# A change to a kernel

A Trainium2 kernel in Tile. Each change is traced through the code before it is run; then its result is given, and at the end why.

## The inputs

From the reference program:

~~~python
D_MODEL = 1024
BATCH = 1
SEQ = 512
DEPTH = 2
N_A = DEPTH // 2
N_B = DEPTH - N_A
HG_HEADS = 8
HG_EXPAND = 128
HG_FDIM = HG_HEADS * HG_EXPAND
HG_HEAD_V = D_MODEL // HG_HEADS
HG_CHUNK = 64
DA_HEADS = 8
DA_HEAD_DIM = D_MODEL // (2 * DA_HEADS)
DA_V_DIM = 2 * DA_HEAD_DIM
DA_QDIM = DA_HEADS * 2 * DA_HEAD_DIM
DA_VDIM_TOTAL = DA_HEADS * DA_V_DIM
Q_BLOCK = 128
REL_BUCKETS = 32
REL_MAX_DIST = 128
D_FF = 2816
CONV_W = 3
EPS = 1e-6
kernel_name = 'yoco_hgrn2_diffattn_convffn'
_drawn_inputs = setup_inputs
def setup_inputs(seed: int = 0) -> dict:
    key = jax.random.key(seed)
    ks = jax.random.split(key, 22)
    def nrm(k, shape, scale):
        return jax.random.normal(k, shape, jnp.float32) * scale
    def gain(k, shape):
        return 1.0 + nrm(k, shape, 0.02)
    D = D_MODEL
    return {
        'x': nrm(ks[0], (BATCH, SEQ, D), 1.0),
        'a_w_in': nrm(ks[1], (N_A, D, 3 * HG_FDIM + HG_HEADS * HG_HEAD_V), D ** -0.5),
        'a_w_out': nrm(ks[2], (N_A, HG_HEADS * HG_HEAD_V, D), (HG_HEADS * HG_HEAD_V) ** -0.5),
        'a_gnorm': gain(ks[3], (N_A, HG_HEADS * HG_HEAD_V)),
        'a_lb_logits': nrm(ks[4], (N_A + 1, HG_FDIM), 0.5),
        'b_w_q': nrm(ks[5], (N_B, D, DA_QDIM), D ** -0.5),
        'b_w_o': nrm(ks[6], (N_B, DA_VDIM_TOTAL, D), DA_VDIM_TOTAL ** -0.5),
        'b_lam_q1': nrm(ks[7], (N_B, DA_HEAD_DIM), 0.1),
        'b_lam_k1': nrm(ks[8], (N_B, DA_HEAD_DIM), 0.1),
        'b_lam_q2': nrm(ks[9], (N_B, DA_HEAD_DIM), 0.1),
        'b_lam_k2': nrm(ks[10], (N_B, DA_HEAD_DIM), 0.1),
        'b_subln': gain(ks[11], (N_B, DA_V_DIM)),
        'kv_norm': gain(ks[12], (D,)),
        'kv_w': nrm(ks[13], (D, DA_QDIM + DA_VDIM_TOTAL), D ** -0.5),
        'rel_table': nrm(ks[14], (REL_BUCKETS, DA_HEADS), 0.5),
        'norm_mix': gain(ks[15], (DEPTH, D)),
        'norm_ffn': gain(ks[16], (DEPTH, D)),
        'ffn_w_up': nrm(ks[17], (DEPTH, D, 2 * D_FF), D ** -0.5),
        'ffn_conv_w': nrm(ks[18], (DEPTH, CONV_W, 2 * D_FF), CONV_W ** -0.5),
        'ffn_conv_b': nrm(ks[19], (DEPTH, 2 * D_FF), 0.02),
        'ffn_w_down': nrm(ks[20], (DEPTH, D_FF, D), D_FF ** -0.5),
        'final_norm': gain(ks[21], (D,)),
    }
def setup_inputs(seed=0):
    import zlib
    import numpy as np
    out = dict(_drawn_inputs(seed))
    spreads = {}
    factors = {'a_gnorm': 4.178,
     'b_lam_k1': 24.272,
     'b_lam_q2': 21.912,
     'b_lam_k2': 33.955,
     'b_subln': 24.53,
     'kv_norm': 4.083,
     'norm_ffn': 2.907,
     'final_norm': 7.537,
     'b_lam_q1': 8.0,
     'ffn_conv_b': 2.777}
    for name, (base, spread) in spreads.items():
        noise = np.random.default_rng([zlib.crc32(name.encode()), seed]).standard_normal(out[name].shape)
        drawn = base * np.exp(spread * noise) if base else spread * noise
        out[name] = __import__('jax').numpy.asarray(drawn.astype(out[name].dtype))
    for name, factor in factors.items():
        out[name] = (out[name] * factor).astype(out[name].dtype)
    return out
~~~

## The kernel

This version passes the check below. Parts that the changes do not touch are left out, as marked.

~~~python
import math
from contextlib import ExitStack
import numpy as np
import concourse.bass as bass
import concourse.tile as tile
from concourse import mybir
from concourse._compat import with_exitstack
F32 = mybir.dt.float32
F32R = mybir.dt.float32r
I32 = mybir.dt.int32
AF = mybir.ActivationFunctionType
ALU = mybir.AluOpType
AX = mybir.AxisListType
PSUM = bass.MemoryType.PSUM
P = 128
T = 512
D = 1024
KD = D // P
NH = 8
DFF = 2816
KF = DFF // P
EPS = 1e-6
KB, QB = 6, 3
class Trunk:
    def __init__(self, tc, a, o):
        self.tc, self.nc, self.a, self.o = tc, tc.nc, a, o
    def enter(self, ctx):
        tc = self.tc
        self.cp = ctx.enter_context(tc.tile_pool(name="const", bufs=1))
        self.wp = ctx.enter_context(tc.tile_pool(name="weights", bufs=3))
        self.xp = ctx.enter_context(tc.tile_pool(name="xsplit", bufs=2 * KD))
        self.sp = ctx.enter_context(tc.tile_pool(name="small", bufs=2))
        self.dp = ctx.enter_context(tc.tile_pool(name="scratch", bufs=1, space=bass.MemoryType.DRAM))
    def const(self, shape, name, src=None, dt=F32):
        t = self.cp.tile(shape, dt, tag=name, name=name)
        if src is not None:
            self.nc.sync.dma_start(t, src)
        return t
    def split(self, x, hi, lo, gain=None):
        nc = self.nc
        if gain is None:
            i = nc.scalar.copy(hi, x)
            j = nc.vector.tensor_tensor(lo, x, hi.bitcast(F32), ALU.subtract)
        else:
            i = nc.scalar.activation(hi, x, AF.Identity, scale=gain)
            j = nc.vector.scalar_tensor_tensor(lo, x, gain, hi.bitcast(F32), ALU.mult, ALU.subtract)
        self.last = (i.ins, j.ins)
    def x_split(self, n, g, pool=None):
        pool = pool or self.xp
        g = None if g is None else self.gain(g, n)
        hi = pool.tile([P, T], F32R, tag="xs", name=f"xh{n}", bufs=2 * KD)
        lo = pool.tile([P, T], F32R, tag="xs", name=f"xl{n}", bufs=2 * KD)
        self.split(self.x[n], hi, lo, g)
        return hi, lo
    def weights(self, src, width=1024, gain=None, k0=0, cols=P):
        st = self.wp.tile([P, 1024], F32, tag="wst", name="wst", bufs=3)
        self.nc.sync.dma_start(st[:, :width], src)
        return self.weight_parts(st, width, gain, k0, cols)
    def weight_tiles(self):
        return (self.wp.tile([P, 1024], F32R, tag="whi", name="whi"),
                self.wp.tile([P, 1024], F32R, tag="wlo", name="wlo"))
    def weight_parts(self, st, width=1024, gain=None, k0=0, cols=P):
        hi, lo = self.weight_tiles()
        if gain is None:
            self.split(st[:, :width], hi[:, :width], lo[:, :width])
        else:
            for k in range(width // cols):
                c = slice(k * cols, (k + 1) * cols)
                self.split(st[:, c], hi[:, c], lo[:, c], self.gain(gain, k0 + k))
        return hi, lo
    def mm3(self, out, s, m, start, stop):
        mm = self.nc.tensor.matmul
        mm(out, s[0], m[0], start=start, stop=False)
        mm(out, s[0], m[1], start=False, stop=False)
        mm(out, s[1], m[0], start=False, stop=stop)
    def banks(self, ctx, name, **tags):
        self.ps = ctx.enter_context(self.tc.tile_pool(name=f"ps_{name}", bufs=1, space=PSUM, reuse_waits="tile"))
        self.tags = tags
    def bank(self, tag="mm"):
        n, size = self.tags[tag]
        return self.ps.tile([P, size * T], F32, tag=tag, name=tag, bufs=n)
    def proj(self, ps, w, xs, ks, first=0, last=KD - 1):
        hi, lo = w[0], w[1]
        for k in ks:
            j = k - w[2] if len(w) > 2 else k
            c = slice(j * P, (j + 1) * P)
            self.mm3(ps, (hi[:, c], lo[:, c]), xs[k], k == first, k == last)
    def proj_first(self, items, xs, last, between=()):
        for n, (ps, w) in enumerate(items):
            self.proj(ps, w, xs, range(last))
            if n < len(between):
                between[n]()
        for ps, w in items:
            self.proj(ps, w, xs, [last])
    def norm_steps(self, acc, name, tag):
        got = []
        return (lambda: got.append(self.sums(acc, tag)),
                lambda: got.append(self.rstd(got[0], name, tag))), got
    def sq_add(self, acc, x, first):
        nc = self.nc
        if first:
            nc.scalar.activation(acc, x, AF.Square)
        else:
            sq = self.sp.tile([P, T], F32, tag="sq", name="sq", bufs=2)
            nc.scalar.activation(sq, x, AF.Square)
            nc.vector.tensor_tensor(acc, acc, sq, ALU.add)
    def rsqrt(self, out, ms, n):
        v, sp = self.nc.vector, self.sp
        def tmp(dt=F32):
            return sp.tile([P, 4], dt, tag="rs", name="rs", bufs=6)[:, :n]
        i = tmp(I32)
        v.tensor_scalar(i, ms.bitcast(I32), -0.5, float(0x5F3759DF), ALU.mult, ALU.add)
        r = i.bitcast(F32)
        for step in range(3):
            t, u, rn = tmp(), tmp(), out if step == 2 else tmp()
            v.scalar_tensor_tensor(t, r, -0.5, ms, ALU.mult, ALU.mult)
            v.tensor_tensor(u, t, r, ALU.mult)
            v.scalar_tensor_tensor(rn, u, 1.5, r, ALU.add, ALU.mult)
            r = rn
    def sums(self, acc, tag, chunks=range(4)):
        ss = self.bank(tag)
        for c in chunks:
            self.nc.tensor.matmul(ss[:, c:c + 1], acc[:, c * P:(c + 1) * P], self.ones[:, 0:1], start=True, stop=True)
        return ss
    def rstd(self, ss, name, tag, n=D):
        nc, sp = self.nc, self.sp
        ms = sp.tile([P, 4], F32, tag="rms", name=f"rms_{name}")
        nc.vector.tensor_scalar(ms, ss[:, 0:4], 1.0 / n, EPS, ALU.mult, ALU.add)
        rc = sp.tile([P, 4], F32, tag="rcol", name=f"rcol_{name}")
        self.rsqrt(rc, ms, 4)
        dg = sp.tile([P, 4, P], F32, tag="rdiag", name=f"rdiag_{name}", bufs=1)
# ... lines 132 to 135 left out
        rb = sp.tile([P, T], F32, tag="rbc", name=f"rbc_{name}")
        nc.scalar.copy(rb, rb_ps)
        return rb, rc
    def setup(self):
        nc, a = self.nc, self.a
        nc.scalar.preload_act_table_set("sigmoid_and_others")
        self.gains = self.cp.tile([P, 7, KD], F32, tag="gains", name="gains")
        nc.scalar.dma_start(self.gains, a["gains"])
        self.x = [self.const([P, T], f"x{n}") for n in range(KD)]
        self.ones = self.const([P, P], "ones")
        nc.gpsimd.memset(self.ones, 1.0)
    def setup_rest(self):
        nc, a = self.nc, self.a
        pk = self.cp.tile([P, 497], F32, tag="pack", name="pack")
        nc.scalar.dma_start(pk, a["pack"])
        self.ident = pk[:, 0:128]
        self.lbl = pk[:, 128:144].rearrange("p (r h) -> p r h", r=2)
        self.cw = pk[:, 144:408].rearrange("p (l i n) -> p l i n", l=2, i=3)
        self.cb = pk[:, 408:496].rearrange("p (l n) -> p l n", l=2)
        self.subg = pk[:, 496:497]
        self.mask = self.cp.tile([P, 144], I32, tag="mask", name="mask")
        nc.scalar.dma_start(self.mask, a["c_mask"])
    def gain(self, which, n):
        return self.gains[:, which, n:n + 1]
    def hgrn(self, start, xs, acc, on_tile):
        tc, nc, a, sp = self.tc, self.nc, self.a, self.sp
        v, s = nc.vector, nc.scalar
        with ExitStack() as ctx:
            hp = ctx.enter_context(tc.tile_pool(name="hgrn", bufs=1))
# ... lines 165 to 175 left out
            dl = hp.tile([P, NH], F32, tag="dl", name="dl")
            v.tensor_tensor(dl, self.lbl[:, 0], self.lbl[:, 1], ALU.subtract)
            lb = hp.tile([P, NH], F32, tag="lb", name="lb")
            om = hp.tile([P, NH], F32, tag="om", name="om")
            s.activation(lb, dl, AF.Sigmoid)
            s.activation(om, dl, AF.Sigmoid, scale=-1.0)
            scd = [hp.tile([P, 4, P], F32, tag=f"scd{i}", name=f"scd{i}") for i in range(2)]
            sd = [hp.tile([P, 4, 32], F32, tag=f"sd{i}", name=f"sd{i}") for i in range(2)]
            for t in scd + sd:
                nc.gpsimd.memset(t, 0.0)
            oacc = hp.tile([P, T], F32, tag="oacc", name="oacc")
            ys = [(hp.tile([P, T], F32R, tag=f"yh{h}", name=f"yh{h}"),
                   hp.tile([P, T], F32R, tag=f"yl{h}", name=f"yl{h}")) for h in range(NH)]
            def big(tag, name, bufs):
                return hp.tile([P, T], F32, tag=tag, name=name, bufs=bufs)
            def project(n):
                w = self.weights(a["w_fqg"][n])
                ps = self.bank("mm")
                self.proj(ps, w, xs, range(KD))
                return ps
            def values(qt):
                ws = [self.weights(a["w_i"][qt, hf]) for hf in range(2)]
                vt = hp.tile([P, 4, 256], F32, tag="vt", name="vt", bufs=2)
                for j in range(4):
                    ps = self.bank("mm")
                    tk = slice(j * P, (j + 1) * P)
                    for k in range(KD):
                        hi, lo = ws[k // 4]
                        c = slice((k % 4) * 256, (k % 4) * 256 + 256)
                        self.mm3(ps[:, :256], (xs[k][0][:, tk], xs[k][1][:, tk]), (hi[:, c], lo[:, c]),
                                 k == 0, k == KD - 1)
                    s.activation(vt[:, j], ps[:, :256], AF.Identity, scale=rc[:, j:j + 1])
                return vt
            def prep(h, f_ps, q_ps):
# ... lines 210 to 215 left out
                F = big("F", "F", 1)
# ... lines 217 to 223 left out
                r1 = hp.tile([P, 10, P], F32, tag="r1", name="r1", bufs=2)
# ... lines 225 to 232 left out
                suf = hp.tile([P, 2, P], F32, tag="suf", name="suf")
                tot = hp.tile([P, P], F32, tag="tot", name="tot")
# ... lines 235 to 243 left out
                r2 = hp.tile([P, 7, 32, 4], F32, tag="r2", name="r2", bufs=1)
# ... lines 245 to 252 left out
                su2 = hp.tile([P, 2, 32], F32, tag="su2", name="su2")
                tot16 = hp.tile([P, 32], F32, tag="tot16", name="tot16")
# ... lines 255 to 269 left out
                while b < 128:
# ... lines 271 to 279 left out
                    tn = hp.tile([P, n], F32, tag=f"tot{2 * b}", name=f"tot{2 * b}")
# ... lines 281 to 284 left out
            def intra(h, vt, r1, r2, qs, ks, tt):
# ... lines 286 to 300 left out
                for u in range(8):
                    c, g = u // 2, u % 2
                    mm(pb[64 * g:64 * g + 32, 64 + c * 32:96 + c * 32], ks[32][:, 64 * u:64 * u + 32],
                       qs[32][:, 64 * u + 32:64 * u + 64], start=True, stop=True, tile_position=(0, 64 * g))
                for c in range(4):
                    mm(pb[0:64, 192 + c * 64:256 + c * 64], ks[64][:, P * c:P * c + 64],
                       qs[64][:, P * c + 64:P * c + 128], start=True, stop=True, tile_position=(0, 0))
                ch = lambda t, c: t[:, c * P:(c + 1) * P]
                vh = lambda j: vt[:, j, (h % 2) * P:(h % 2 + 1) * P]
                q128, k128 = qs[128], ks[128]
                pk = self.bank("at")
                for c in range(3):
                    nc.tensor.transpose(ch(pk, c), ch(k128, c), self.ident)
                kt = hp.tile([P, 3 * P], F32, tag="kt", name="kt")
                s.copy(kt, pk[:, 0:3 * P])
                pv = self.bank("at")
                for c in range(3):
                    mm(ch(pv, c), ch(kt, c), vh(c), start=True, stop=True)
                S = hp.tile([P, 3, P], F32, tag="S", name="S")
                s.copy(S[:, 0], ch(pv, 0))
                for c in (1, 2):
                    v.scalar_tensor_tensor(S[:, c], S[:, c - 1], tt[:, c:c + 1], ch(pv, c), ALU.mult, ALU.add)
                sdt, sct = sd[h % 2], scd[h % 2]
                pav = pa.rearrange("p (c x) -> p c x", c=4)
# ... lines 325 to 331 left out
                def put(dst, m, src):
                    m = m.unsqueeze(1).broadcast_to([P, 4] + list(m.shape)[1:])
                    v.copy_predicated(dst, m, src)
                put(sdv[:, :, 0:4], m1[:, 0:4], p1[:, :, 0:4])
# ... lines 336 to 338 left out
                for n in range(2):
                    put(sd16[:, :, 1:4, n], m2[:, 0:3, n], p2[:, :, 0:3, n])
                    put(sd16[:, :, 2:4, n], m2[:, 3:5, n], p2[:, :, 3:5, n])
                    put(sd16[:, :, 3, n], m2[:, 5, n], p2[:, :, 5, n])
                m16 = mk[:, 128:144].unsqueeze(1).broadcast_to([P, 4, 16])
                v.copy_predicated(sdt[:, :, 16:32], m16, pb[:, 0:64].rearrange("p (c o) -> p c o", c=4))
                for g in range(4):
                    row = slice(32 * g, 32 * g + 32)
                    s.copy(sct[row, :, 32 * g:32 * g + 32], sdt[row])
                for g in range(2):
                    row = slice(64 * g, 64 * g + 32)
                    s.copy(sct[row, :, 64 * g + 32:64 * g + 64],
                           pb[row, 64:192].rearrange("p (c o) -> p c o", c=4))
                s.copy(sct[0:64, :, 64:128], pb[0:64, 192:448].rearrange("p (c o) -> p c o", c=4))
                po = self.bank("at")
                for j in range(4):
                    mm(ch(po, j), vh(j), sct[:, j], start=True, stop=(j == 0))
                    if j:
                        mm(ch(po, j), S[:, j - 1], ch(q128, j), start=False, stop=True)
                return po
            def gate(h, g_ps):
                ge, sg = big("tmp", "ge", 4), big("tmp", "sg", 4)
                v.tensor_tensor(ge, g_ps, rb, ALU.mult)
                s.activation(sg, ge, AF.Sigmoid)
                gg = big("gg", "gg", 2)
                v.tensor_tensor(gg, ge, sg, ALU.mult)
                return gg
            def keep(h, po):
                o = big("o", "o", 2)
                self.sq_add(oacc, po, h == 0)
                s.copy(o, po)
                return o
            def readout(h, o, gg):
                y = big("tmp", "y", 4)
                v.scalar_tensor_tensor(y, o, self.gain(6, h), gg, ALU.mult, ALU.mult)
                self.split(y, *ys[h])
            vt, pr, o = {}, {}, {}
            for h in range(NH):
                if h:
                    f_ps, q_ps = project(3 * h), project(3 * h + 1)
                pr[h] = prep(h, f_ps, q_ps)
                if h % 2 == 0:
                    vt[h // 2] = values(h // 2)
                if h:
                    o[h - 1] = keep(h - 1, intra(h - 1, vt[(h - 1) // 2], *pr.pop(h - 1)))
                if h > 1:
                    readout(h - 2, o[h - 2], gate(h - 2, project(3 * h - 4)))
                if h == 2:
                    self.bias_vector()
            gg = [gate(h, project(3 * h + 2)) for h in (NH - 2, NH - 1)]
            readout(NH - 2, o[NH - 2], gg[0])
            o[NH - 1] = keep(NH - 1, intra(NH - 1, vt[3], *pr.pop(NH - 1)))
            readout(NH - 1, o[NH - 1], gg[1])
            steps, got = self.norm_steps(oacc, "o", "at")
            self.residual(a["w_ao"], ys, KD, on_tile, lambda: got[1][0], True, between=steps,
                          extra=[self.bank("at") for _ in range(2)])
    def residual(self, w_src, ys, kt, on_tile, rb=None, late=False, extra=(), between=(), final=None):
        v = self.nc.vector
        def finish(n, ps):
            if rb is not None:
                t = self.sp.tile([P, T], F32, tag="res", name="res", bufs=1)
                v.tensor_tensor(t, ps, rb(), ALU.mult)
                v.tensor_tensor(self.x[n], self.x[n], t, ALU.add)
            else:
                v.tensor_tensor(self.x[n], self.x[n], ps, ALU.add)
            on_tile(n)
        n0 = 0
        if late:
            n0 = 3
            banks = (list(extra) + [self.bank() for _ in range(n0)])[:n0]
            items = [(banks[n], self.weights(w_src[n])) for n in range(n0)]
            self.proj_first(items, ys, kt - 1, between)
            for n in range(n0):
                finish(n, items[n][0])
        for n in range(n0, KD):
            if final is not None and n == KD - 1:
                self.last_tile(w_src[n], ys, kt, *final)
                break
            ps = self.bank()
            for k0 in range(0, kt, 8):
                wd = min(8, kt - k0)
                w = self.weights(w_src[n, :, k0 * P:(k0 + wd) * P], wd * P) + (k0,)
                self.proj(ps, w, ys, range(k0, k0 + wd), 0, kt - 1)
            finish(n, ps)
    def last_tile(self, w_src, ys, kt, acc, out):
        nc, v, sp = self.nc, self.nc.vector, self.sp
        ws = []
        for k0 in range(0, kt, 8):
            wd = min(8, kt - k0)
            ws.append(self.weights(w_src[:, k0 * P:(k0 + wd) * P], wd * P))
        x = self.x[KD - 1]
        def product(ps, half, ks):
            t = slice(half * 256, half * 256 + 256)
            for k in ks:
                hi, lo = ws[k // 8]
                c = slice(k % 8 * P, k % 8 * P + P)
                self.mm3(ps[:, :256], (hi[:, c], lo[:, c]), (ys[k][0][:, t], ys[k][1][:, t]), k == 0, k == kt - 1)
        def squares(ps, half):
            t = slice(half * 256, half * 256 + 256)
            v.tensor_tensor(x[:, t], x[:, t], ps[:, :256], ALU.add)
            sq = sp.tile([P, T], F32, tag="sq", name="sq", bufs=2)
            nc.scalar.activation(sq[:, t], x[:, t], AF.Square)
            v.tensor_tensor(acc[:, t], acc[:, t], sq[:, t], ALU.add)
        def factor(half):
            ss = self.sums(acc, "mm", (2 * half, 2 * half + 1))
            ms = sp.tile([P, 4], F32, tag="rms", name="rms_fin")
            v.tensor_scalar(ms[:, :2], ss[:, 2 * half:2 * half + 2], 1.0 / D, EPS, ALU.mult, ALU.add)
            rc = sp.tile([P, 4], F32, tag="rcol", name="rcol_fin")
            self.rsqrt(rc[:, :2], ms[:, :2], 2)
            dg = sp.tile([P, 4, P], F32, tag="rdiag", name="rdiag_fin", bufs=1)
            for c in range(2):
                v.tensor_scalar(dg[:, c], self.ident, rc[:, c:c + 1], None, ALU.mult)
            return dg
        def finish(half, dg):
            t = slice(half * 256, half * 256 + 256)
            rb_ps = self.bank()
            nc.tensor.matmul(rb_ps[:, :256], self.ones, dg[:, 0:2].rearrange("p c t -> p (c t)"), start=True, stop=True)
            rb = sp.tile([P, T], F32, tag="rbc", name="rbc_fin")
            nc.scalar.copy(rb[:, :256], rb_ps[:, :256])
            for n0 in range(0, KD, 2):
                y = self.xp.tile([P, 2, 256], F32, tag="xs", name="fin", bufs=2 * KD)
                for n in (n0, n0 + 1):
                    if n in (3, 6):
                        g = self.xp.tile([P, T], F32, tag="xs", name="fing", bufs=2 * KD)
                        nc.scalar.activation(g[:, :256], self.x[n][:, t], AF.Identity, scale=self.gain(5, n))
                        nc.gpsimd.tensor_tensor(y[:, n - n0], g[:, :256], rb[:, :256], ALU.mult)
                    else:
                        v.scalar_tensor_tensor(y[:, n - n0], self.x[n][:, t], self.gain(5, n), rb_ps[:, :256],
                                               ALU.mult, ALU.mult)
                (nc.sync if n0 % 4 else nc.scalar).dma_start(
                    out[n0:n0 + 2, :, t].rearrange("n p t -> p n t"), y)
        first, second = self.bank(), self.bank()
        product(first, 0, range(kt))
        squares(first, 0)
        product(second, 1, range(8))
        dg = factor(0)
        product(second, 1, range(8, kt))
        finish(0, dg)
        squares(second, 1)
        finish(1, factor(1))
    def ffn(self, layer, xs, acc, on_tile, final=None):
        tc, nc, a = self.tc, self.nc, self.a
        v, s = nc.vector, nc.scalar
        with ExitStack() as ctx:
            fp = ctx.enter_context(tc.tile_pool(name=f"ffn{layer}", bufs=1, reuse_waits="tile"))
            self.banks(ctx, f"ffn{layer}", mm=(8, 1))
            us = [fp.tile([P, T + 2], F32, tag=f"u{i}", name=f"u{i}") for i in range(3)]
            for u in us:
                nc.gpsimd.memset(u[:, 0:2], 0.0)
            hid = [(fp.tile([P, T], F32R, tag=f"hh{j}", name=f"hh{j}"),
                    fp.tile([P, T], F32R, tag=f"hl{j}", name=f"hl{j}")) for j in range(KF)]
            count = 0
            def conv(ps, n):
                nonlocal count
                u = us[count % 3]
                count += 1
                w = lambda i: self.cw[:, layer, i, n:n + 1]
                v.tensor_tensor(u[:, 2:], ps, rb, ALU.mult)
                c = fp.tile([P, T], F32, tag="c", name="c", bufs=3)
                s.activation(c, u[:, 2:], AF.Identity, bias=self.cb[:, layer, n:n + 1], scale=w(2))
                v.scalar_tensor_tensor(c, u[:, 1:T + 1], w(1), c, ALU.mult, ALU.add)
                v.scalar_tensor_tensor(c, u[:, 0:T], w(0), c, ALU.mult, ALU.add)
                return c
            def pair(j, pg, pv):
                cg = conv(pg, j)
                s.activation(cg, cg, AF.Silu)
                cv = conv(pv, KF + j)
                v.tensor_tensor(cv, cv, cg, ALU.mult)
                self.split(cv, *hid[j])
            up = a["w_up"][layer]
            first = [(self.bank("mm"), self.weights(up[n])) for n in range(3)]
            steps, got = self.norm_steps(acc, f"f{layer}", "mm")
            self.proj_first(first, xs, KD - 1, steps)
            rb = got[1][0]
            ps3 = self.bank("mm")
            self.proj(ps3, self.weights(up[3]), xs, range(KD))
            pair(0, first[0][0], first[1][0])
            pair(1, first[2][0], ps3)
            for j in range(2, KF):
                pp = []
                for n in (2 * j, 2 * j + 1):
                    ps = self.bank("mm")
                    self.proj(ps, self.weights(up[n]), xs, range(KD))
                    pp.append(ps)
                pair(j, *pp)
            self.residual(a["w_down"][layer], hid, KF, on_tile, final=final)
    def bias_vector(self):
        nc, a = self.nc, self.a
        tab = self.sp.tile([P, T], F32, tag="sq", name="btab", bufs=2)
        nc.scalar.dma_start(tab[0:32, 0:NH + 384], a["rel"])
        u = self.sp.tile([P, T], F32, tag="sq", name="bvec", bufs=2)
        nc.scalar.dma_start(u[0:NH, 0:384], a["c_neg"])
        ps = self.bank("at")
        nc.tensor.matmul(ps[:NH, :384], tab[0:32, 0:NH], tab[0:32, NH:NH + 384], start=True, stop=True)
        nc.vector.tensor_tensor(u[0:NH, 0:384], u[0:NH, 0:384], ps[:NH, :384], ALU.add)
        self.bdram = self.dp.tile([NH, 384], F32, tag="bdram", name="bdram")
        nc.sync.dma_start(self.bdram, u[0:NH, 0:384])
    def attention(self, xkv, acc, on_tile):
        tc, nc, a = self.tc, self.nc, self.a
        v, s = nc.vector, nc.scalar
        mm = nc.tensor.matmul
        with ExitStack() as ctx:
            ap = ctx.enter_context(tc.tile_pool(name="attn", bufs=2, reuse_waits="tile"))
            self.banks(ctx, "attn", mm=(2, 1), sc=(2, 2), ot=(2, 1))
            anti = ap.tile([P, P], F32, tag="anti", name="anti", bufs=1)
            nc.sync.dma_start(anti, a["c_anti"])
            nb = ap.tile([P, NH, 256], F32, tag="nb", name="nb", bufs=1)
            def bias(h0):
                hk = ap.tile([P, 2, 256], F32, tag="pm", name="hk")
                for i in range(2):
                    row = self.bdram[h0 + i, 0:256]
                    nc.sync.dma_start(hk[:, i], bass.AP(row.tensor, row.offset, [[1, P], [1, 256]]))
                pb = self.bank("ot")
                mm(pb, anti, hk.rearrange("p i x -> p (i x)"), start=True, stop=True)
                s.copy(nb[:, h0:h0 + 2].rearrange("p i x -> p (i x)"), pb)
            def minus_lambda():
                lm = ap.tile([64, 4], F32, tag="lm", name="lm", bufs=1)
                nc.sync.dma_start(lm, a["lam"])
                pr = ap.tile([64, 2], F32, tag="lmp", name="lmp", bufs=1)
                v.tensor_tensor(pr, lm[:, 0:4:2], lm[:, 1:4:2], ALU.mult)
                pl = self.bank("ot")
                mm(pl[:, 0:2], self.ones[0:64, :], pr, start=True, stop=True)
                e = ap.tile([P, 2], F32, tag="lme", name="lme", bufs=1)
                s.activation(e, pl[:, 0:2], AF.Exp)
                d = ap.tile([P, 1], F32, tag="lmd", name="lmd", bufs=1)
                v.tensor_tensor(d, e[:, 1:2], e[:, 0:1], ALU.subtract)
                lam = ap.tile([P, 1], F32, tag="lam", name="lam", bufs=1)
                v.tensor_scalar(lam, d, -LAMBDA_INIT, None, ALU.add)
                return lam
            kq_w = [self.weights(a["w_kq"][n], gain=2 + n) for n in range(2)]
            items = [(self.bank(), w) for w in kq_w]
            steps, got = self.norm_steps(acc, "n1", "ot")
            self.proj_first(items, xkv, KD - 1, steps)
            rb, rc = got[1]
            rbq = ap.tile([P, T], F32, tag="rbq", name="rbq", bufs=1)
            v.tensor_scalar(rbq, rb, -0.125, None, ALU.mult)
            ys = [(ap.tile([P, T], F32R, tag=f"yh{h}", name=f"yh{h}", bufs=1),
                   ap.tile([P, T], F32R, tag=f"yl{h}", name=f"yl{h}", bufs=1)) for h in range(NH)]
            def evac(ps, by):
                t = ap.tile([P, T], F32, tag="kq", name="kq")
                v.tensor_tensor(t, ps, by, ALU.mult)
                return t
            lower, upper = slice(0, 64), slice(64, 128)
            def queries(ps):
                q = evac(ps, rbq)
                t = ap.tile([P, 2, T], F32R, tag="qs", name="qs")
                for c, (own, other) in enumerate(((lower, upper), (upper, lower))):
                    s.copy(t[own, c], q[own])
                    v.tensor_tensor(t[other, c], q[own], t[own, c].bitcast(F32), ALU.subtract)
                return t
            def keys(ps):
                k = evac(ps, rb)
                hi = ap.tile([P, 2, T], F32R, tag="kh", name="kh")
                lo = ap.tile([P, T], F32R, tag="kl", name="kl")
                for c, (own, other) in enumerate(((lower, upper), (upper, lower))):
                    s.copy(hi[own, c], k[own])
                    nc.gpsimd.tensor_copy(hi[other, c], k[own])
                    v.tensor_tensor(lo[own], k[own], hi[own, c].bitcast(F32), ALU.subtract)
                return hi, lo
            def values(qt):
                ws = [self.weights(a["w_v"][qt, hf], gain=2, k0=4 * hf, cols=256) for hf in range(2)]
                vt = ap.tile([P, 4, 256], F32, tag="vt", name="vt")
                for j in range(4):
                    ps = self.bank()
                    tk = slice(j * P, (j + 1) * P)
                    for k in range(KD):
                        hi, lo = ws[k // 4]
                        c = slice((k % 4) * 256, (k % 4) * 256 + 256)
                        self.mm3(ps[:, :256], (xkv[k][0][:, tk], xkv[k][1][:, tk]), (hi[:, c], lo[:, c]),
                                 k == 0, k == KD - 1)
                    s.activation(vt[:, j], ps[:, :256], AF.Identity, scale=rc[:, j:j + 1])
                return vt
            def head(h, kt, qt, vt):
                sums = ap.tile([P, 2, 4], F32, tag="sums", name="sums")
                r0 = ap.tile([P, 4], F32, tag="r0", name="r0")
                po = self.bank("ot")
                ms = ap.tile([P, 4], F32, tag="oms", name="oms")
                for i in range(4):
                    n = (i + 1) * P
                    far = max(0, n - 256)
                    sc = self.bank("sc").rearrange("p (c x) -> p c x", c=2)
                    for c in range(2):
                        row = slice(64 * c, 64 * c + 64)
                        qi = slice(i * P, (i + 1) * P)
                        mm(sc[:, c, :n], qt[:, c, qi], kt[0][:, c, 0:n], start=True, stop=False)
                        mm(sc[:, c, :n], qt[row, c, qi], kt[1][row, 0:n], start=False, stop=True)
                    st = ap.tile([P, 2, 2], F32, tag="stat", name="stat", bufs=4)
                    if far:
                        v.tensor_reduce(st[:, :, 0], sc[:, :, 0:far], AX.X, ALU.min)
                    pt = ap.tile([P, 2, T], F32, tag="p", name="p", bufs=2)
                    for c in range(2):
                        v.tensor_tensor_reduce(sc[:, c, far:n], sc[:, c, far:n], nb[:, h, 256 - n + far:], 1.0,
                                               st[:, c, 0:1] if far else 3e38, ALU.add, ALU.min, st[:, c, 1:2])
                        s.activation(pt[:, c, :n], sc[:, c, :n], AF.Exp, bias=st[:, c, 1:2], scale=-1.0,
                                     accum_out=sums[:, c, i:i + 1])
                    r1 = ap.tile([P, 2], F32, tag="r1", name="r1", bufs=4)
                    v.reciprocal(r1[:, 0:1], sums[:, 1, i:i + 1])
                    v.scalar_tensor_tensor(r1[:, 1:2], sums[:, 0, i:i + 1], r1[:, 0:1], lam, ALU.mult, ALU.mult)
                    at = ap.tile([P, T], F32, tag="pm", name="at")
                    v.scalar_tensor_tensor(at[:, :n], pt[:, 1, :n], r1[:, 1:2], pt[:, 0, :n], ALU.mult, ALU.add)
                    tp = self.bank("ot")
                    for j in range(i + 1):
                        nc.tensor.transpose(tp[:, j * P:(j + 1) * P], at[:, j * P:(j + 1) * P], self.ident)
                    aT = ap.tile([P, T], F32, tag="aT", name="aT")
                    s.copy(aT[:, :n], tp[:, :n])
                    oi = slice(i * P, (i + 1) * P)
                    for j in range(i + 1):
                        mm(po[:, oi], aT[:, j * P:(j + 1) * P],
                           vt[:, j, (h % 2) * P:(h % 2 + 1) * P], start=(j == 0), stop=(j == i))
                    v.reciprocal(r0[:, i:i + 1], sums[:, 0, i:i + 1])
                    sq = self.sp.tile([P, T], F32, tag="sq", name="sq", bufs=2)
                    s.activation(sq[:, :P], po[:, oi], AF.Square, scale=r0[:, i:i + 1], accum_out=ms[:, i:i + 1])
                me = ap.tile([P, 4], F32, tag="ome", name="ome")
                v.tensor_scalar(me, ms, 1.0 / P, EPS, ALU.mult, ALU.add)
                r = ap.tile([P, 4], F32, tag="or", name="or")
                self.rsqrt(r, me, 4)
                v.tensor_tensor(r, r, r0, ALU.mult)
                on = ap.tile([P, T], F32, tag="on", name="on")
                for i in range(4):
                    oi = slice(i * P, (i + 1) * P)
                    s.activation(on[:, oi], po[:, oi], AF.Identity, scale=r[:, i:i + 1])
                tp = self.bank("ot")
                for i in range(4):
                    oi = slice(i * P, (i + 1) * P)
                    nc.tensor.transpose(tp[:, oi], on[:, oi], self.ident)
                self.split(tp, *ys[h], self.subg2)
            for h in range(NH):
                if h:
                    kp = self.bank()
                    self.proj(kp, self.weights(a["w_kq"][2 * h], gain=2), xkv, range(KD))
                    qp = self.bank()
                    self.proj(qp, self.weights(a["w_kq"][2 * h + 1], gain=3), xkv, range(KD))
                else:
                    kp, qp = items[0][0], items[1][0]
                kt, qt = keys(kp), queries(qp)
                if h % 2 == 0:
                    vt = values(h // 2)
                if h == 0:
                    lam = minus_lambda()
                    for h0 in range(0, NH, 2):
                        bias(h0)
                head(h, kt, qt, vt)
            b2 = self.bank("sc")
            self.residual(a["w_o"], ys, KD, on_tile, None, True, extra=[b2[:, 0:T], b2[:, T:2 * T]])
LAMBDA_INIT = 0.8 - 0.6 * math.exp(-0.3 * 1)
def build(tc, a, o, stop=None):
    nc = tc.nc
    with ExitStack() as ctx:
        t = Trunk(tc, a, o)
        t.enter(ctx)
        t.setup()
        def stage(g):
            acc = t.sp.tile([P, T], F32, tag="acc", name="acc")
            xs = []
            def on_tile(n):
                if g is not None:
                    xs.append(t.x_split(n, None if g == "plain" else g))
                t.sq_add(acc, t.x[n], n == 0)
            return xs, acc, on_tile
        xs, acc, _ = stage(0)
        st = [t.wp.tile([P, 1024], F32, tag="wst", name="wst", bufs=3) for _ in range(2)]
        for what, n in (("x", 0), (0, 0), ("x", 1), (1, 0), ("x", 2), ("x", 3), (0, 1), (1, 1),
                        ("x", 4), ("x", 5), ("x", 6), ("x", 7)):
            if what == "x":
                nc.sync.dma_start(t.x[n], a["x_t"][n])
            else:
                c = slice(n * T, (n + 1) * T)
                nc.sync.dma_start(st[what][:, c], a["w_fqg"][what][:, c])
        raw = [t.weight_tiles() for _ in range(2)]
        for n in range(KD):
            xs.append(t.x_split(n, 0))
            if n in (0, 3):
                c = slice(0, T) if n == 0 else slice(T, 2 * T)
                for w, (hi, lo) in zip(st, raw):
                    t.split(w[:, c], hi[:, c], lo[:, c])
        def dump():
            for n in range(KD):
                nc.sync.dma_start(o["out_t"][n], t.x[n])
        nxt = stage(1)
        t.hgrn(raw, xs, acc, nxt[2])
        t.subg2 = t.const([P, 1], "subg2")
        nc.vector.tensor_scalar(t.subg2, t.subg, 1.0 - LAMBDA_INIT, None, ALU.mult)
        if stop == "x1":
            return dump()
        xs, acc, nxt = nxt[0], nxt[1], stage("plain")
        t.ffn(0, xs, acc, nxt[2])
        if stop == "x2":
            return dump()
        xs, acc, nxt = nxt[0], nxt[1], stage(4)
        t.attention(xs, acc, nxt[2])
        if stop == "x3":
            return dump()
        xs, acc, nxt = nxt[0], nxt[1], stage(None)
        t.ffn(1, xs, acc, nxt[2], (nxt[1], o["out_t"]))
def columns(vec):
    return np.ascontiguousarray(vec.reshape(-1, P).T)
def by_tile(w):
    k, n = w.shape
    return np.ascontiguousarray(w.reshape(k // P, P, n // P, P).transpose(2, 1, 0, 3).reshape(n // P, P, k))
def by_quarter(w):
    return np.ascontiguousarray(w.reshape(2, 4, P, 4, 256).transpose(3, 0, 2, 1, 4).reshape(4, 2, P, 1024))
def score_mask():
    s = np.arange(P) % 32
    m = np.zeros((P, 144), np.int32)
    kinds = [("q", 0), ("q", 1), ("q", 2), ("q", 3), (1, 0), (2, 0), (2, 1), (3, 0), (3, 2), (3, 1)]
    for y, (i, g) in enumerate(kinds):
        for n in range(8):
            if i == "q":
                m[:, y * 8 + n] = s == 4 * n + g
            else:
                m[:, y * 8 + n] = s == 4 * n + i - 1 - g
    kinds = [(1, 0), (2, 0), (3, 0), (2, 1), (3, 1), (3, 2)]
    for y, (i, g) in enumerate(kinds):
        for n in range(2):
            m[:, 80 + y * 8 + n * 4:80 + y * 8 + n * 4 + 4] = (s // 4 == 4 * n + i - 1 - g)[:, None]
    m[:, 128:144] = (s < 16)[:, None]
    return m
def t5_buckets():
    edges = [0] + list(range(1, 16))
    rel = 128 - (np.arange(384) - 127)
    bucket = np.where(rel < 16, rel, 0)
# ... lines 760 to 763 left out
    for y in range(384):
        if rel[y] >= 0:
            hot[bucket[y], y] += 1
            hot[31, y] -= 1
    neg = np.broadcast_to(np.where(rel >= 0, 0, -1e30).astype(np.float32), (NH, 384))
    return hot, np.ascontiguousarray(neg)
def pack(i):
    hot, neg = t5_buckets()
    i = {k: np.asarray(v) for k, v in i.items()}
    w_in = i["a_w_in"][0]
    q, f, iv, g = (w_in[:, n * D:(n + 1) * D] for n in range(4))
    fqg = np.stack([by_tile(f), by_tile(q), by_tile(g)], 1).reshape(24, P, D)
    d = {
# ... lines 777 to 793 left out
        "w_v": by_quarter(i["kv_w"][:, D:]),
        "w_o": by_tile(i["b_w_o"][0]),
        "c_neg": neg,
        "c_anti": np.ascontiguousarray(-np.eye(P, dtype=np.float32)[::-1]),
# ... lines 798 to 800 left out
def kernel(**inputs):
# ... lines 802 to 805 left out
    a = {k[3:-5]: nc.dram_tensor(k, v.shape, mybir.dt.from_np(v.dtype), kind="ExternalInput").ap()
         for k, v in arrays.items()}
    out = nc.dram_tensor("out_0_dram", (KD, P, T), F32, kind="ExternalOutput").ap()
# ... lines 809 to 811 left out
    got = np.asarray(r.results[0]["out_0_dram"]).reshape(D, T)
    return np.ascontiguousarray(got.T).reshape(1, T, D)
~~~

## The check

Each version is built for the chip and then run in the instruction-level simulator with its race detector on. The run must end, and the outputs must be finite and agree with the reference within bounds. A version can fail by a data race, a semaphore race, a deadlock, NaN or inf, wrong values, a read of memory that it has not written, or a refusal by the build. The simulator fills memory that was never written with NaN and refuses most reads of bytes that still belong to an earlier tile. Tile gives a tile its slot at its first write; tiles of one tag take their slots in the order in which the code first writes them, while other ready work may be reordered; a deadlock over slots is found when the kernel is built. The race detector takes semaphore waits and drains, with what follows from them, as order. Queue order serves between TensorE's matmuls and transposes, except in the row-tile case below; on another engine it does not order a compute instruction's write after an earlier compute instruction's read, whatever the distance. It also counts as data races, when nothing orders them, two engines on one PSUM bank and 32-partition quadrant, reads included; two matmuls from different row tiles of one tiling mode into one bank and quadrant; and two Pool instructions in which different Q7 cores both read or both write the same 16 partitions, the cores being counted from each operand's start partition. A wait on an engine's compute instruction covers its earlier compute instructions. Most reads of SBUF or PSUM bytes last written under another tensor's name are refused, padding included.

## Change 1, to the kernel above

~~~diff
--- before.py
+++ after.py
@@ -420,6 +420,28 @@
                 w = self.weights(w_src[n, :, k0 * P:(k0 + wd) * P], wd * P) + (k0,)
                 self.proj(ps, w, ys, range(k0, k0 + wd), 0, kt - 1)
             finish(n, ps)
+    def residual_halves(self, w_src, ys, on_tile, extra):
+        v, half = self.nc.vector, KD // 2
+        def add(n, ps):
+            v.tensor_tensor(self.x[n], self.x[n], ps, ALU.add)
+        def load(n, k0):
+            return self.weights(w_src[n, :, k0 * P:(k0 + half) * P], half * P) + (k0,)
+        for n in range(KD):
+            ps = self.bank()
+            self.proj(ps, load(n, 0), ys, range(half), 0, half - 1)
+            add(n, ps)
+        items = [(ps, load(n, half)) for n, ps in enumerate(list(extra) + [self.bank()])]
+        for ps, w in items:
+            self.proj(ps, w, ys, range(half, KD - 1), half)
+        for n, (ps, w) in enumerate(items):
+            self.proj(ps, w, ys, [KD - 1], half)
+            add(n, ps)
+            on_tile(n)
+        for n in range(len(items), KD):
+            ps = self.bank()
+            self.proj(ps, load(n, half), ys, range(half, KD), half)
+            add(n, ps)
+            on_tile(n)
     def last_tile(self, w_src, ys, kt, acc, out):
         nc, v, sp = self.nc, self.nc.vector, self.sp
         ws = []
@@ -539,24 +561,26 @@
         mm = nc.tensor.matmul
         with ExitStack() as ctx:
             ap = ctx.enter_context(tc.tile_pool(name="attn", bufs=2, reuse_waits="tile"))
-            self.banks(ctx, "attn", mm=(2, 1), sc=(2, 2), ot=(2, 1))
+            self.banks(ctx, "attn", mm=(2, 1), sc=(4, 1), po=(2, 1))
             anti = ap.tile([P, P], F32, tag="anti", name="anti", bufs=1)
             nc.sync.dma_start(anti, a["c_anti"])
-            nb = ap.tile([P, NH, 256], F32, tag="nb", name="nb", bufs=1)
             def bias(h0):
+                nb = ap.tile([P, 2, T], F32, tag="nb", name="nb")
+                nc.gpsimd.memset(nb[:, :, 0:256], 0.0)
                 hk = ap.tile([P, 2, 256], F32, tag="pm", name="hk")
                 for i in range(2):
                     row = self.bdram[h0 + i, 0:256]
                     nc.sync.dma_start(hk[:, i], bass.AP(row.tensor, row.offset, [[1, P], [1, 256]]))
-                pb = self.bank("ot")
+                pb = self.bank("sc")
                 mm(pb, anti, hk.rearrange("p i x -> p (i x)"), start=True, stop=True)
-                s.copy(nb[:, h0:h0 + 2].rearrange("p i x -> p (i x)"), pb)
+                s.copy(nb[:, :, 256:T], pb.rearrange("p (i x) -> p i x", i=2))
+                return nb
             def minus_lambda():
                 lm = ap.tile([64, 4], F32, tag="lm", name="lm", bufs=1)
                 nc.sync.dma_start(lm, a["lam"])
                 pr = ap.tile([64, 2], F32, tag="lmp", name="lmp", bufs=1)
                 v.tensor_tensor(pr, lm[:, 0:4:2], lm[:, 1:4:2], ALU.mult)
-                pl = self.bank("ot")
+                pl = self.bank("sc")
                 mm(pl[:, 0:2], self.ones[0:64, :], pr, start=True, stop=True)
                 e = ap.tile([P, 2], F32, tag="lme", name="lme", bufs=1)
                 s.activation(e, pl[:, 0:2], AF.Exp)
@@ -567,7 +591,7 @@
                 return lam
             kq_w = [self.weights(a["w_kq"][n], gain=2 + n) for n in range(2)]
             items = [(self.bank(), w) for w in kq_w]
-            steps, got = self.norm_steps(acc, "n1", "ot")
+            steps, got = self.norm_steps(acc, "n1", "sc")
             self.proj_first(items, xkv, KD - 1, steps)
             rb, rc = got[1]
             rbq = ap.tile([P, T], F32, tag="rbq", name="rbq", bufs=1)
@@ -608,59 +632,55 @@
                                  k == 0, k == KD - 1)
                     s.activation(vt[:, j], ps[:, :256], AF.Identity, scale=rc[:, j:j + 1])
                 return vt
-            def head(h, kt, qt, vt):
+            def head(h, kt, qt, vt, nb):
                 sums = ap.tile([P, 2, 4], F32, tag="sums", name="sums")
                 r0 = ap.tile([P, 4], F32, tag="r0", name="r0")
-                po = self.bank("ot")
                 ms = ap.tile([P, 4], F32, tag="oms", name="oms")
+                po = self.bank("po")
                 for i in range(4):
                     n = (i + 1) * P
-                    far = max(0, n - 256)
-                    sc = self.bank("sc").rearrange("p (c x) -> p c x", c=2)
+                    oi = slice(i * P, n)
+                    sc = [self.bank("sc")[:, :n] for c in range(2)]
+                    st = ap.tile([P, 2], F32, tag="stat", name="stat", bufs=4)
+                    pt = ap.tile([P, 2, T], F32, tag="p", name="p")
                     for c in range(2):
                         row = slice(64 * c, 64 * c + 64)
-                        qi = slice(i * P, (i + 1) * P)
-                        mm(sc[:, c, :n], qt[:, c, qi], kt[0][:, c, 0:n], start=True, stop=False)
-                        mm(sc[:, c, :n], qt[row, c, qi], kt[1][row, 0:n], start=False, stop=True)
-                    st = ap.tile([P, 2, 2], F32, tag="stat", name="stat", bufs=4)
-                    if far:
-                        v.tensor_reduce(st[:, :, 0], sc[:, :, 0:far], AX.X, ALU.min)
-                    pt = ap.tile([P, 2, T], F32, tag="p", name="p", bufs=2)
+                        mm(sc[c], qt[:, c, oi], kt[0][:, c, 0:n], start=True, stop=False)
+                        mm(sc[c], qt[row, c, oi], kt[1][row, 0:n], start=False, stop=True)
                     for c in range(2):
-                        v.tensor_tensor_reduce(sc[:, c, far:n], sc[:, c, far:n], nb[:, h, 256 - n + far:], 1.0,
-                                               st[:, c, 0:1] if far else 3e38, ALU.add, ALU.min, st[:, c, 1:2])
-                        s.activation(pt[:, c, :n], sc[:, c, :n], AF.Exp, bias=st[:, c, 1:2], scale=-1.0,
+                        v.tensor_tensor_reduce(sc[c], sc[c], nb[:, h % 2, T - n:], 1.0, 3e38, ALU.add, ALU.min,
+                                               st[:, c:c + 1])
+                        s.activation(pt[:, c, :n], sc[c], AF.Exp, bias=st[:, c:c + 1], scale=-1.0,
                                      accum_out=sums[:, c, i:i + 1])
                     r1 = ap.tile([P, 2], F32, tag="r1", name="r1", bufs=4)
                     v.reciprocal(r1[:, 0:1], sums[:, 1, i:i + 1])
                     v.scalar_tensor_tensor(r1[:, 1:2], sums[:, 0, i:i + 1], r1[:, 0:1], lam, ALU.mult, ALU.mult)
                     at = ap.tile([P, T], F32, tag="pm", name="at")
                     v.scalar_tensor_tensor(at[:, :n], pt[:, 1, :n], r1[:, 1:2], pt[:, 0, :n], ALU.mult, ALU.add)
-                    tp = self.bank("ot")
+                    tp = self.bank("sc")
                     for j in range(i + 1):
                         nc.tensor.transpose(tp[:, j * P:(j + 1) * P], at[:, j * P:(j + 1) * P], self.ident)
                     aT = ap.tile([P, T], F32, tag="aT", name="aT")
                     s.copy(aT[:, :n], tp[:, :n])
-                    oi = slice(i * P, (i + 1) * P)
                     for j in range(i + 1):
                         mm(po[:, oi], aT[:, j * P:(j + 1) * P],
                            vt[:, j, (h % 2) * P:(h % 2 + 1) * P], start=(j == 0), stop=(j == i))
                     v.reciprocal(r0[:, i:i + 1], sums[:, 0, i:i + 1])
                     sq = self.sp.tile([P, T], F32, tag="sq", name="sq", bufs=2)
                     s.activation(sq[:, :P], po[:, oi], AF.Square, scale=r0[:, i:i + 1], accum_out=ms[:, i:i + 1])
+                o = ap.tile([P, T], F32, tag="o", name="o")
+                s.copy(o, po)
                 me = ap.tile([P, 4], F32, tag="ome", name="ome")
                 v.tensor_scalar(me, ms, 1.0 / P, EPS, ALU.mult, ALU.add)
                 r = ap.tile([P, 4], F32, tag="or", name="or")
                 self.rsqrt(r, me, 4)
                 v.tensor_tensor(r, r, r0, ALU.mult)
-                on = ap.tile([P, T], F32, tag="on", name="on")
+                by_token = o.rearrange("p (i x) -> p i x", i=4)
+                v.tensor_tensor(by_token, by_token, r.unsqueeze(2).broadcast_to([P, 4, P]), ALU.mult)
+                tp = self.bank("sc")
                 for i in range(4):
                     oi = slice(i * P, (i + 1) * P)
-                    s.activation(on[:, oi], po[:, oi], AF.Identity, scale=r[:, i:i + 1])
-                tp = self.bank("ot")
-                for i in range(4):
-                    oi = slice(i * P, (i + 1) * P)
-                    nc.tensor.transpose(tp[:, oi], on[:, oi], self.ident)
+                    nc.tensor.transpose(tp[:, oi], o[:, oi], self.ident)
                 self.split(tp, *ys[h], self.subg2)
             for h in range(NH):
                 if h:
@@ -673,13 +693,11 @@
                 kt, qt = keys(kp), queries(qp)
                 if h % 2 == 0:
                     vt = values(h // 2)
+                    nb = bias(h)
                 if h == 0:
                     lam = minus_lambda()
-                    for h0 in range(0, NH, 2):
-                        bias(h0)
-                head(h, kt, qt, vt)
-            b2 = self.bank("sc")
-            self.residual(a["w_o"], ys, KD, on_tile, None, True, extra=[b2[:, 0:T], b2[:, T:2 * T]])
+                head(h, kt, qt, vt, nb)
+            self.residual_halves(a["w_o"], ys, on_tile, [self.bank("po") for _ in range(2)])
 LAMBDA_INIT = 0.8 - 0.6 * math.exp(-0.3 * 1)
 def build(tc, a, o, stop=None):
     nc = tc.nc
~~~

### Trace

1. Hunks in order.
- New `residual_halves`: reads `w_o`, `ys`; tags wst, whi, wlo, PSUM "mm" and "po"; adds into `self.x[n]` twice.
- Banks: mm 2×1, sc 4×1, po 2×1.
- `bias` allocates `nb` [P,2,T] (tag nb, 2 slots): GpSimd memset, ScalarE copy; `pb` moves to "sc".
- `pl` and the norm steps move to "sc".
- `head`: `po` on its own tag, two one-bank score tiles, one reduce over all n keys, `tp` on "sc", new tile `o` replacing `on`, a broadcast multiply.
- Loop: `bias(h)` at even heads; call of `residual_halves`.

2. PSUM total: 2+4+2 = 8 banks of [P,512] fp32, equal to the old 2+4+2. It fits.

3. SBUF space. The `attn` pool is counted per partition. `nb` was [P,8,256] fp32 with `bufs=1`: 8192 B. It is now [P,2,512] fp32 = 4096 B in the pool's 2 slots: 8192 B. `on` (2×2048 B) is replaced by `o` (2×2048 B). `p` had `bufs=2` and now takes the pool's 2. `stat` shrinks from 16 B to 8 B of data per partition. Growth is nil.

4. Does the new bias slice match the old one? The old `nb[:, h]` has 256 columns; the new `nb[:, h%2]` holds zeros in 0:256 and the old row in 256:512.
- i=0, n=128: old far=0, slice 128:256; new `T - n:` = 384:512, which is old 128:256.
- i=1, n=256: old 0:256; new 256:512.
- i=2, n=384: old far=128, keys 128:384 get 0:256; new 128:512, so keys 0:128 get zero and keys 128:384 get old 0:256.
- i=3, n=512: keys 0:256 get zero, keys 256:512 get the row.
The old code left far keys unbiased and fed their minimum in as the seed. A minimum from 3e38 over all n gives the same number. `bias(h)` at h=2 loads rows 2 and 3 into i=0,1, and head 3 reads index 1. The values agree.

5. Is `nb` written before it is read? `memset(nb[:, :, 0:256])` and `s.copy(nb[:, :, 256:T], ...)` cover all 512 columns of both rows under the name nb. GpSimd writes SBUF, which is legal. It is a single Pool instruction starting at partition 0, like its Pool neighbours in `keys` that read from partition 0 or 64 of other tiles, so the bytes are disjoint and the memset reads nothing. `nb` of head 4 takes the slot of head 0, whose last reader is head 1's reduce, traced earlier and dependent on neither.

6. Slots of "sc". Tiles in write order at entry: `ss`, then the tile that `rstd` takes with its tag (those lines are left out), then `pb`, `pl`, then per trip sc0, sc1, tp. Per head that is 13 tiles. Each tile's readers precede the write four tiles on: sc0 and sc1 of trip 0 are released by their Exp, tp by `s.copy(aT...)`. Trip 1's tp needs only a slot freed by trip 0. The last `tp` of a head is released by `self.split(tp, *ys[h], self.subg2)`, which needs no further PSUM. At most three are needed together, against four slots, so no cycle forms.

7. Slots of "pm" (2): `hk` of head 2 follows `at` of head 1, trip 3. `hk` is released by the `anti` matmul into `pb`, which needs an "sc" slot that earlier readers free. Each `at` is released by its transposes. The chain runs backwards in trace order only.

8. "po": one tile per head, released by `s.copy(o, po)`; all four column blocks are written by then. Groups at `po[:, oi]` are sequential: `start=(j == 0)` of block i comes after block i−1 closed, and the Trainium skill, "PSUM — Partial Sum Buffer", states that such a start clears bits and keeps data. The copy therefore sees all blocks.

9. Row tiles into a score bank. For c=1, `mm(sc[1], qt[row, 1, oi], kt[1][row, 0:n])` uses rows 64:128, after a full 128-row matmul into the same bank. These two are of different tiling modes. The two 64-row matmuls, rows 0:64 and 64:128, go to `sc[0]` and `sc[1]`, live tiles in different banks. Across slot reuse, a VectorE and a ScalarE access lie between the old writer and the new one, and the new write follows the release, giving semaphore order. `pl` (rows 0:64) is covered the same way by its Exp reader.

10. Operands of the widened reduce: `sc[c]` is the one PSUM tensor input, `nb` is SBUF, the output is fp32 into PSUM, and `st[:, c:c + 1]` is written before the Exp uses it as bias. Only columns `:n` are written and read. ScalarE's Exp depends on that in-place write, so the two engines do not meet on the bank.

11. The new scaling. `by_token` is [P,4,128]; `r` is [P,4], broadcast along the last axis with step 0. Partition p, block i is token 128i+p, and `r[p, i]` is its factor, as in the removed activations. Both inputs are SBUF starting at partition 0. The removed activations carried the dependence on `r` and the release of `po`; the multiply now reads `r`, the copy releases `po`, and the transposes read `o` after the multiply writes it.

12. `residual_halves`, first half. `load(n, 0)` takes columns 0:512, tuple third entry 0; `proj` runs k=0..3 with start at 0 and stop at `half - 1` = 3. Eight trips through 2 "mm" banks, each released by `add`. Is `self.x[n]` still needed unmodified? `xkv` and `acc` were formed from it in the earlier `on_tile`, so those reads precede the add.

13. Second half. `items` holds two "po" banks and one "mm" bank, n=0,1,2, with three weight pairs live. `whi` and `wlo` have the pool's 3 slots and `wst` is freed by the split, so three fit. `load(n, 4)`: j = k−4 runs 0..3, columns up to 512, inside the split width. `range(4, 7)` starts at k=4; `[7]` has `k == first` false and `k == last` true. The three open groups lie in three banks. For n=3..7, `range(4, 8)` starts at 4 and stops at 7. Every x[n] receives k=0..7 exactly once, and `on_tile(n)` runs once, n=0 first, after the second add.

14. Slot cycle through `on_tile`? The "xs" tag has 16 slots, all held by `xkv`. The new splits need slots freed by the last readers of `xkv`: head 7's projections and `values(3)`, which depend on nothing in the residual. The extra "po" banks wait for the copies of heads 6 and 7. All waits point backwards in trace order.

15. Weighing. No printed line yields a fault: space is unchanged, indices agree, slots suffice. The riskiest new access is the full-width read `nb[:, h % 2, T - n:]`, closed by `nc.gpsimd.memset(nb[:, :, 0:256], 0.0)` together with the copy into 256:T. A residual risk is a slot deadlock if early first-half work is reordered. The version is expected to pass.

Verdict before the run: it passes the check (chance of passing: 80 in 100).

### Result

The version passed the check.

## Why change 1 passed

A near version failed with a data race:

~~~text
PsumBankConflict: PSUM bank conflict (core 0): PE WRITE(sc_6184) and the earlier PE WRITE(sc_6184) both use PSUM bank 2, partitions 0-31, and nothing orders them: the earlier instruction is PE instruction #3489 and engine PE is only synchronized with PE instructions through #3438. PSUM collision: two Tensor Engine matmuls from different row tiles (stationary operands at SBUF partitions 0 and 64, tiling mode 64x128) write the same PSUM bank quadrant (partitions 0-127 and 0-127) without ordering. The PE array runs different row tiles of one tiling mode concurrently; on trn2 this is NRT error 1004 (PSUM_COLLISION) at 4 or more fp32 columns per matmul and silently wrong sums at 1-2 columns.
[cut]
~~~

From that version to this one:

~~~diff
--- before.py
+++ after.py
@@ -641,9 +641,5 @@
                     n = (i + 1) * P
                     oi = slice(i * P, n)
-                    if i < 2:
-                        sc = self.bank("sc").rearrange("p (c x) -> p c x", c=2)
-                        sc = [sc[:, c, :n] for c in range(2)]
-                    else:
-                        sc = [self.bank("sc")[:, :n] for c in range(2)]
+                    sc = [self.bank("sc")[:, :n] for c in range(2)]
                     st = ap.tile([P, 2], F32, tag="stat", name="stat", bufs=4)
                     pt = ap.tile([P, 2, T], F32, tag="p", name="p")
~~~

The weakest place was the score matmuls in `head`. The second matmul of each component, `mm(sc[c], qt[row, c, oi], kt[1][row, 0:n], start=False, stop=True)`, takes its stationary operand from partition 0 for c=0 and from partition 64 for c=1: two row tiles of one 64x128 tiling mode. The check and the message both count two such writes into one bank and quadrant as a collision, since queue order does not serve across row tiles. The Trainium skill, "PSUM — Partial Sum Buffer", states the same and reports error 1004 measured on trn2.

The line `sc = [self.bank("sc")[:, :n] for c in range(2)]` keeps it right: two live tiles, hence two banks, on every trip.

The near version, for `i < 2`, cut one tile with `rearrange("p (c x) -> p c x", c=2)`. Under `sc=(4, 1)` that tile is one bank of 512 columns, so the halves were columns 0:256 and 256:512 of the same bank. The message shows both writes on sc_6184, bank 2, stationary partitions 0 and 64. The original kernel had the same `rearrange`, but `sc=(2, 2)` made the tile 1024 columns, one bank per half. The pass is a simulator result; the chip was not run.

The trace in hindsight. The forecast was right, and step 9 decided it: the two 64-row matmuls go to different banks. Step 1 says of `residual_halves` that it "adds into `self.x[n]` twice", which holds. Step 5 is right that `nb` is fully written, but its reason for clearing the GpSimd memset is wrong: the check's Pool rule is stated in partitions and cores, so disjoint bytes do not clear it. The memset writes partitions 64:128 with cores 4 to 7, while `nc.gpsimd.tensor_copy(hi[other, c], k[own])` for c=0 writes them with cores 0 to 3. The run reported no race on that pair; the printed lines do not show what orders it. Step 6 rested partly on the left-out lines of `rstd` for one "sc" tile. Step 10 assumed that the widened `tensor_tensor_reduce` was legal. The build and run settle both, and also the slot deadlock doubted in step 15. Step 15 named the `nb` read as the riskiest access; the near version shows that the bank split of step 9 was where a fault actually arose.

To carry over. When a change alters the size of a PSUM tag, recount which bank each slice of the tile lands in, and confirm that matmuls whose stationary operands start at partitions 0 and 64 in one tiling mode still write different banks or quadrants, or have a wait or an explicit drain between them.
